# A change to a kernel

A Trainium2 kernel in raw Bass. Each change is traced through the code before it is run; then its result is given, and at the end why.

## The inputs

From the reference program:

~~~python
D_MODEL = 1024
BATCH = 1
SEQ = 256
DEPTH = 2
HEAD_DIM = 128
QBLOCK = 128
A_HEADS = 4
A_KV_RANK = 256
IDX_HEADS = 4
IDX_DIM = 64
DSA_TOPK = 256
B_HEADS = 4
CMP_LEN = 32
CMP_STRIDE = 16
SEL_BLOCK = 64
N_SEL = 8
WINDOW = 512
C_HEADS = 8
NUM_BUCKETS = 32
MAX_DISTANCE = 128
D_FF = 2816
N_EXPERTS = 8
TOP_K = 2
EXPERT_FF = 3584
RMS_EPS = 1e-6
NEG_BIG = -1e30
N_EVEN = (DEPTH + 1) // 2
N_ODD = DEPTH // 2
EVEN_SPLITS = (A_HEADS * HEAD_DIM, A_KV_RANK, IDX_HEADS * IDX_DIM, IDX_DIM, IDX_HEADS,
               B_HEADS * HEAD_DIM, 6 * HEAD_DIM, 3 * B_HEADS)
EVEN_IN = sum(EVEN_SPLITS)
MIX_EVEN = (A_HEADS + B_HEADS) * HEAD_DIM
MIX_ODD = C_HEADS * HEAD_DIM
kernel_name = 'hybrid_dsa_nsa_stickbreak_moe'
_drawn_inputs = setup_inputs
def setup_inputs(seed: int = 0) -> dict:
    key = jax.random.key(seed)
    ks = jax.random.split(key, 32)
    f32 = jnp.float32
    def nrm(k, shape, scale):
        return jax.random.normal(k, shape, f32) * scale
    def gain(k, shape):
        return 1.0 + 0.02 * jax.random.normal(k, shape, f32)
    hd = HEAD_DIM
    return {
        'x': nrm(ks[0], (BATCH, SEQ, D_MODEL), 1.0),
        'rel_bias': nrm(ks[1], (NUM_BUCKETS, A_HEADS + B_HEADS), 0.2),
        'ev_norm_mix': gain(ks[2], (N_EVEN, D_MODEL)),
        'ev_w_in': nrm(ks[3], (N_EVEN, D_MODEL, EVEN_IN), D_MODEL ** -0.5),
        'ev_kv_norm': gain(ks[4], (N_EVEN, A_KV_RANK)),
        'ev_w_uk': nrm(ks[5], (N_EVEN, A_KV_RANK, hd), A_KV_RANK ** -0.5),
        'ev_w_uv': nrm(ks[6], (N_EVEN, A_KV_RANK, hd), A_KV_RANK ** -0.5),
        'ev_cmp_pos': nrm(ks[7], (N_EVEN, 2, CMP_LEN, hd), 0.02),
        'ev_cmp_w1': nrm(ks[8], (N_EVEN, 2, CMP_LEN * hd, hd), (CMP_LEN * hd) ** -0.5),
        'ev_cmp_w2': nrm(ks[9], (N_EVEN, 2, hd, hd), hd ** -0.5),
        'ev_w_out': nrm(ks[10], (N_EVEN, MIX_EVEN, D_MODEL), MIX_EVEN ** -0.5),
        'ev_norm_ffn': gain(ks[11], (N_EVEN, D_MODEL)),
        'ev_w_gate': nrm(ks[12], (N_EVEN, D_MODEL, D_FF), D_MODEL ** -0.5),
        'ev_w_up': nrm(ks[13], (N_EVEN, D_MODEL, D_FF), D_MODEL ** -0.5),
        'ev_w_down': nrm(ks[14], (N_EVEN, D_FF, D_MODEL), D_FF ** -0.5),
        'od_norm_mix': gain(ks[15], (N_ODD, D_MODEL)),
        'od_w_qkv': nrm(ks[16], (N_ODD, D_MODEL, 3 * MIX_ODD), D_MODEL ** -0.5),
        'od_w_out': nrm(ks[17], (N_ODD, MIX_ODD, D_MODEL), MIX_ODD ** -0.5),
        'od_norm_ffn': gain(ks[18], (N_ODD, D_MODEL)),
        'od_w_router': nrm(ks[19], (N_ODD, D_MODEL, N_EXPERTS), D_MODEL ** -0.5),
        'od_w_gate': nrm(ks[20], (N_ODD, N_EXPERTS, D_MODEL, EXPERT_FF), D_MODEL ** -0.5),
        'od_w_up': nrm(ks[21], (N_ODD, N_EXPERTS, D_MODEL, EXPERT_FF), D_MODEL ** -0.5),
        'od_w_down': nrm(ks[22], (N_ODD, N_EXPERTS, EXPERT_FF, D_MODEL), EXPERT_FF ** -0.5),
        'final_norm': gain(ks[23], (D_MODEL,)),
    }
def setup_inputs(seed=0):
    import zlib
    import numpy as np
    out = dict(_drawn_inputs(seed))
    spreads = {}
    factors = {'ev_kv_norm': 8.0,
     'ev_cmp_pos': 4.459,
     'od_norm_ffn': 2.718,
     'final_norm': 8.401,
     'od_norm_mix': 3.641}
    for name, (base, spread) in spreads.items():
        noise = np.random.default_rng([zlib.crc32(name.encode()), seed]).standard_normal(out[name].shape)
        drawn = base * np.exp(spread * noise) if base else spread * noise
        out[name] = __import__('jax').numpy.asarray(drawn.astype(out[name].dtype))
    for name, factor in factors.items():
        out[name] = (out[name] * factor).astype(out[name].dtype)
    return out
~~~

## The kernel

This version passes the check below. Parts that the changes do not touch are left out, as marked.

~~~python
from contextlib import ExitStack
import numpy as np
import concourse.bass as bass
from concourse import mybir
F32 = mybir.dt.float32
F32R = mybir.dt.float32r
ALU = mybir.AluOpType
ACT = mybir.ActivationFunctionType
AX = mybir.AxisListType
P = 128
SEQ = 256
D = 1024
KD = D // P
T = SEQ // P
HD = 128
# ... lines 16 to 21 left out
CMP_LEN, CMP_STRIDE = 32, 16
NCMP = (SEQ - CMP_LEN) // CMP_STRIDE + 1
NCP = NCMP + 1
# ... lines 25 to 27 left out
NE = 8
# ... lines 29 to 32 left out
SCALE = HD ** -0.5
W = 512
# ... lines 35 to 42 left out
UNIT = 2048
R = 6
# ... lines 45 to 50 stand in the diff
    half = NB // 2
    large = half + (np.log(np.maximum(dist, 1).astype(np.float32) / half)
# ... lines 53 to 73 left out
    for c, (_, w) in enumerate(MOE_CHUNKS):
# ... lines 75 to 91 left out
def build(nc, x_d, rel_bias, ev_norm_mix, ev_w_in, ev_kv_norm, ev_w_uk, ev_w_uv, ev_cmp_pos, ev_cmp_w1,
# ... lines 93 to 103 left out
    U_CMP = len(units)
# ... lines 105 to 107 left out
    U_WO = [0, 0]
    U_WO[0] = len(units)
# ... lines 110 to 113 left out
    U_FFN = len(units)
    gate_v, up_v = (w[0].rearrange("(k p) f -> p k f", k=KD) for w in (ev_w_gate, ev_w_up))
    for kind, c, q in ffn_order(FFN_CHUNKS):
# ... lines 117 to 120 left out
        else:
            v = gate_v if kind == "gate" else up_v
            ks = slice(4 * q, 4 * q + 4) if w == W else slice(0, KD)
# ... lines 124 to 130 stand in the diff
    U_MOE = len(units)
    moe_order, GATE_AT, UP_AT, DOWN_AT = moe_plan()
    PER = len(moe_order)
# ... lines 134 to 140 left out
    for n, (pieces, _, _) in enumerate(units):
# ... lines 142 to 147 left out
    def shape_of(n):
        if n < U_MOE:
            return units[n][1:]
        kind, c, _ = moe_order[(n - U_MOE) % PER]
# ... lines 152 to 167 left out
    with ExitStack() as ctx:
# ... lines 169 to 173 left out
        hi = sb("hi", [P, H, UNIT], F32R)
        lo = sb("lo", [P, H, UNIT], F32R)
        x = sb("x", [P, T, D])
        work = sb("work", [P, 4, D])
# ... lines 178 to 181 left out
        xT_hi = sb("xT_hi", [P, KD, SEQ], F32R)
        xT_lo = sb("xT_lo", [P, KD, SEQ], F32R)
        gain = sb("gain", [P, 2, D])
        arena_at = nc.sbuf_base
        sb("arena", [P, 2 * KD * SEQ])
        qT = nc.alloc_sbuf_tensor_at("qT", [P, 8, SEQ], F32, offset=arena_at)
        bias_kT = nc.alloc_sbuf_tensor_at("bias_kT", [P, 8, SEQ], F32, offset=arena_at + 4 * KD * SEQ)
        xT = nc.alloc_sbuf_tensor_at("xT", [P, KD, SEQ], F32, offset=arena_at)
# ... lines 190 to 201 left out
        ident = sb("ident", [P, P])
# ... lines 203 to 214 left out
        stat = sb("stat", [P, 8])
# ... lines 216 to 239 left out
        before = sb("before", [P, P])
# ... lines 241 to 249 left out
        root = sb("root", [P, 1])
        idle_sb = sb("idle_sb", [P, W], F32R)
        ps = ctx.enter_context(nc.psum_tensor("ps", [P, 8, W], F32))
# ... lines 253 to 259 left out
        v1 = kv[:, 0:T * D].rearrange("p (t d) -> p t d", t=T)
# ... lines 261 to 276 left out
        units_used = sem("units_used")
        x_loaded = [sem(f"x_loaded{t}") for t in range(T)]
        first_out_done = sem("first_out_done")
        gain_loaded = [sem(f"gain_loaded{i}") for i in range(5)]
# ... lines 281 to 284 left out
        var_ready = sem("var_ready")
        std_ready = sem("std_ready")
        xs_ready = sem("xs_ready")
        xT_done = sem("xT_done")
        xT_hi_ready = sem("xT_hi_ready")
# ... lines 290 to 297 left out
        proj_copied = sem("proj_copied")
# ... lines 299 to 331 left out
        x_added = sem("x_added")
        squares_done = sem("squares_done")
# ... lines 334 to 346 left out
        sums_copied = [sem(f"sums_copied{t}") for t in range(T)]
# ... lines 348 to 352 left out
        y_added = sem("y_added")
# ... lines 354 to 376 left out
        scatter_added = sem("scatter_added")
# ... lines 378 to 400 left out
        def key_bias(b):
            kind, t = BATCH[b]
            heads = slice(0, AH) if kind == "dsa" else slice(AH, AH + BH)
            if kind == "cmp":
                first = P * (1 - t) + CMP_LEN - 1
# ... lines 406 to 411 left out
        def out_bank(layer, t, n):
            return (2 * n if t else 3 + n) if layer == 0 else 6 - 2 * t + n
        def out_part(layer, u):
            return (u % 2, u // 2) if layer == 0 else (u // 2, u % 2)
        def batch_psum(b, n):
            if n > P:
                return score_psum(SCORE_BANK[b], n)
            return ps[:, SCORE_BANK[b], :].rearrange("p (h s) -> p h s", s=P)[:, :, 0:n]
        def probT_half(b):
# ... lines 421 to 426 stand in the diff
            a, b = shape_of(n)
# ... lines 428 to 432 left out
        def unit3(ring, n):
            a, b = shape_of(n)
            return unit(ring, n).rearrange("p (a b) -> p a b", a=a)
# ... lines 436 to 447 left out
        def dense_h(c):
# ... lines 449 to 457 stand in the diff
            return results[:, i, :]
# ... lines 459 to 462 left out
        def _(sp):
            for t in range(T):
                sp.dma_start(x[:, t, :], x_d[0, P * t:P * t + P, :]).then_inc(x_loaded[t], 16)
            for n, (pieces, a, b) in enumerate(units):
                if n >= R:
                    sp.wait_ge(lo_ready, n - R + 1)
                for src, d, cnt in pieces:
                    sp.dma_start(unit3(raw, n)[:, :, d:d + cnt], src).then_inc(raw_landed[n % R], 16)
# ... lines 471 to 486 left out
        gains = [ev_norm_mix[0], ev_norm_ffn[0], od_norm_mix[0], od_norm_ffn[0], final_norm]
        def row_to_all(row):
            return bass.AP(tensor=row.tensor, offset=row.offset, ap=[[0, P], [1, row.shape[0]]])
        @block.gpsimd
        def _(pool):
# ... lines 492 to 547 left out
            with pool.If(fits):
# ... lines 549 to 558 left out
                for i in range(2 * T):
                    pool.indirect_dma_start(result_row(i), None, result_d, bass.IndirectOffsetOnAxis(
# ... lines 561 to 567 stand in the diff
            def split(n, e=None):
                act.wait_ge(raw_landed[n % R], at(landed(n), e, 16 * PAIR // R))
                if n >= H:
                    act.wait_ge(units_used, at(frees_slot(n), e, PAIR))
                act.activation(unit(hi, n), unit(raw, n), ACT.Copy).then_inc(hi_ready, 1)
            def splits_to(n):
                while done[0] < n:
                    split(done[0])
                    done[0] += 1
            def norm_std(count, col=0):
# ... lines 578 to 601 stand in the diff
            act.dma_start(w2[:], ev_cmp_w2[0].rearrange("j p d -> p j d")).then_inc(small_loaded, 16)
            act.dma_start(kv_gain[:], row_to_all(ev_kv_norm[0])).then_inc(small_loaded, 16)
            act.dma_start(wr[:], od_w_router[0].rearrange("(k p) e -> p k e", k=KD)).then_inc(small_loaded, 16)
            act.dma_start(wr_gain[:], gains[3].rearrange("(k p) -> k p", k=KD)).then_inc(wr_gain_loaded, 16)
            act.dma_start(gain[:, 1, :], row_to_all(gains[1])).then_inc(gain_loaded[1], 16)
            splits_to(2)
            act.wait_ge(diag_done, 1)
            act.activation(diag_sb[:], ps[0:CH, 7, 0:SEQ + P], ACT.Copy).then_inc(diag_copied, 1)
            splits_to(H)
            def projected(n, ahead=2):
                splits_to(n + ahead)
                act.wait_ge(units_used, n)
            projected(2)
            act.activation(iqT, score_psum(0, SEQ)[:, 0:2, :], ACT.Copy).then_inc(proj_copied, 1)
# ... lines 616 to 693 left out
            act.activation(hid3, hid2, ACT.Exp, scale=-2.0 * (2.0 / np.pi) ** 0.5).then_inc(gelu_exp, 1)
# ... lines 695 to 698 left out
            act.activation(ckT[:, 0:NCMP], ps[:, CMP_BANK, 0:NCMP], ACT.Copy).then_inc(ckv_copied, 1)
            act.activation(cv[0:NCMP, :], ps[0:NCMP, CMP_BANK, HD:2 * HD], ACT.Copy).then_inc(ckv_copied, 1)
# ... lines 701 to 703 left out
            batch_probT(6)
# ... lines 705 to 711 stand in the diff
                def to(n):
                    splits_to(first + min(n, total))
# ... lines 714 to 719 left out
                for c, (g_end, u_end, d_end) in enumerate(ends):
                    w = chunks[c][1]
                    to(g_end + 2)
                    act.wait_ge(units_used, first + g_end)
                    for t in range(T):
# ... lines 725 to 727 left out
                        act.activation(work[:, 0, W * t:W * t + w], ps[:, 4 + (4 * c + t) % 3, 0:w], ACT.Silu)\
                            .then_inc(silu_done, 1)
# ... lines 730 to 744 stand in the diff
                if b >= 2:
                    act.wait_ge(sticks_done, b - 1)
                zt = score_psum(4 + 2 * (b % 2), n)
# ... lines 748 to 767 stand in the diff
                copy_probT(NBATCH + b, P * (t + 1), 0)
                if b + 2 < NSTICK:
                    sigmoids(b + 2)
# ... lines 771 to 773 left out
            act.activation(root[:], root[:], ACT.Sqrt)
            act.wait_ge(var_ready, VARS[3])
# ... lines 776 to 782 stand in the diff
            act.wait_ge(sum_ready, 2)
            act.activation(work[:, 0, :], x[:, 0, :], ACT.Square, accum_out=stat[:, 0:1]).then_inc(squares_done, 1)
            act.wait_ge(var_ready, VARS[3] + 1)
            act.activation(stat[:, 2:3], stat[:, 0:1], ACT.Sqrt).then_inc(std_ready, 1)
# ... lines 787 to 792 left out
            def gathered_high(e):
                for b in range(2):
                    act.wait_ge(gathered, 2 * e + b + 1)
                    act.activation(xg_hi[:, 4 * b:4 * b + 4, :], ps[:, 4 + b, :].rearrange("p (k s) -> p k s", k=4),
                                   ACT.Copy).then_inc(xg_hi_ready, 1)
            def y_copy(e):
                act.wait_ge(units_used, first_of(e + 1))
                if e:
                    act.wait_ge(y_stored, 16 * e)
                act.activation(y_out, ps[:, 0:2, :].rearrange("p a n -> p (a n)"), ACT.Copy).then_inc(y_copied, 1)
            def silu(e, c):
                w = MOE_CHUNKS[c][1]
                act.wait_ge(units_used, first_of(e) + UP_AT[c])
                if e or c:
                    act.wait_ge(g_h_done, NCH * e + c)
                act.activation(work[:, 0, 0:w], ps[:, 4:4 + w // W, :].rearrange("p a n -> p (a n)"), ACT.Silu)\
                    .then_inc(g_silu_done, 1)
            def g_hT_high(e, s):
# ... lines 811 to 822 stand in the diff
                done[0] = U_MOE + HM
# ... lines 824 to 857 left out
                act.activation(root[:], root[:], ACT.Sqrt)
                act.wait_ge(y_half_done, 1)
                act.wait_ge(y_stored, 16 * (NE - 1))
# ... lines 861 to 869 stand in the diff
                        while done[0] < min(k + 3, stop):
                            split(U_MOE + done[0], i)
                            done[0] += 1
                    for ep in range(2):
                        for c, (_, w) in enumerate(MOE_CHUNKS):
                            used(PER * ep + UP_AT[c])
                            act.wait_ge(units_used, at(first_of(ep) + UP_AT[c], i, PAIR))
# ... lines 877 to 890 left out
                with act.Fori(0, NE // 2 - 1) as i:
# ... lines 892 to 898 stand in the diff
            def link(ins):
                chain[0] += 1
                ins.then_inc(dve_chain, 1)
                dve.wait_ge(dve_chain, chain[0])
# ... lines 903 to 907 left out
            def splits_to(n):
                while done[0] < n:
                    split(done[0])
                    done[0] += 1
            def mean_square(i, t):
                dve.tensor_scalar(stat[:, t:t + 1], stat[:, t:t + 1], 1.0 / D, EPS, ALU.mult, ALU.add)\
                    .then_inc(var_ready, 1)
            def norm_first(i):
                t = TILES[i][0]
                link(dve.tensor_tensor_reduce(work[:, t, :], x[:, t, :], x[:, t, :], 1.0, 0.0, ALU.mult, ALU.add,
                                              stat[:, t:t + 1]))
                mean_square(i, t)
            def norm_tile(i, n):
                t = TILES[i][n]
                dve.wait_ge(std_ready, VARS[i] + n)
                link(dve.reciprocal(stat[:, 2 + t:3 + t], stat[:, 2 + t:3 + t]))
# ... lines 924 to 941 stand in the diff
            for part, fill in ((rlog, TAKEN), (rtop, TAKEN), (rgate, 0.0), (rpick, 0.0), (rplace, 0.0)):
                dve.memset(part[:], fill)
            dve.memset(blk[:, 4 * CMP_LEN * NCP:].bitcast(F32), 0.0)
# ... lines 945 to 954 stand in the diff
            dve.tensor_scalar(small[:, :, 0:4], small[:, :, 0:4], 0.5, None, ALU.mult).then_inc(small_copied, 1)
# ... lines 956 to 958 left out
            dve.tensor_tensor(wr[:], wr[:], gain_of, ALU.mult).then_inc(wr_ready, 1)
# ... lines 960 to 1112 left out
            normalise(7)
# ... lines 1114 to 1145 stand in the diff
                total = len(ffn_order(chunks))
                def to(n):
                    splits_to(first + min(n, total))
# ... lines 1149 to 1155 left out
                for c, (g_end, u_end, d_end) in enumerate(ends):
# ... lines 1157 to 1161 left out
                    dve.wait_ge(units_used, first + u_end)
                    for t in range(T):
# ... lines 1164 to 1166 left out
                            dve.wait_ge(hT_done, i - T + 1)
# ... lines 1168 to 1197 stand in the diff
                if b >= 2:
# ... lines 1199 to 1202 left out
                for h in range(4):
                    ins = dve.tensor_tensor_scan(pt[:, h, 0:n - 1][:, ::-1], lt[:, h, 1:n][:, ::-1],
                                                 ones[:, 0:n - 1], 1.0, ALU.mult, ALU.mult)
# ... lines 1206 to 1214 stand in the diff
                if b and b + 1 < NSTICK:
# ... lines 1216 to 1218 left out
            def add_half(t, n):
                xs = x[:, t, W * n:W * n + W]
                return dve.tensor_tensor(xs, xs, ps[:, out_bank(1, t, n), :], ALU.add)
            splits_to(U_WO[1] + 4)
            dve.wait_ge(units_used, U_WO[1] + 2)
            add_half(1, 0)
            add_half(0, 0)
            dve.wait_ge(first_out_done, 3)
            add_half(1, 1).then_inc(sum_ready, 1)
            dve.wait_ge(sum_ready, 1)
            norm_first(3)
# ... lines 1230 to 1236 stand in the diff
            norm_tile(3, 1)
# ... lines 1238 to 1265 left out
            def add_scattered(i, e):
                dve.wait_ge(scattered, i + 1)
                t = scatter_tile(i, e)
                xs = x[:, t, W * (i % 2):W * (i % 2) + W]
# ... lines 1270 to 1312 left out
            def gates_soft():
# ... lines 1314 to 1316 left out
                link(dve.tensor_tensor(gt, rexp[:], rpick[:, :, 0:NE], ALU.mult))
                link(dve.tensor_reduce(rsum[:], gt, AX.X, ALU.add))
# ... lines 1319 to 1335 stand in the diff
            before_branch, chain_at = done[0], chain[0]
# ... lines 1337 to 1441 left out
        def _(pe):
            def take(n, e=None):
                pe.wait_ge(lo_ready, at(n + 1, e, PAIR))
            def three(out, s_hi, s_lo, m_hi, m_lo, start, stop):
                pe.matmul(out, s_hi, m_hi, start=start, stop=False, skip_group_check=True)
                pe.matmul(out, s_hi, m_lo, start=False, stop=False, skip_group_check=True)
                return pe.matmul(out, s_lo, m_hi, start=False, stop=stop, skip_group_check=True)
            def project_T(first, blocks, bank, extra=None, norm=None, parts=(0, 1)):
                for q in parts:
                    n = first + q
                    take(n)
                    if norm is not None:
                        features(norm, q)
                    wh, wl = unit3(hi, n), unit3(lo, n)
                    for i in range(blocks):
                        out = ps[:, bank + i // 2, SEQ * (i % 2):SEQ * (i % 2) + SEQ]
                        cols = slice(P * i, P * i + P)
                        for k in range(4):
                            ins = three(out, wh[:, k, cols], wl[:, k, cols], xT_hi[:, 4 * q + k, :],
                                        xT_lo[:, 4 * q + k, :], q == 0 and k == 0 and i % 2 == 0, q == 1 and k == 3)
                    if extra:
                        c0, cn = extra
                        for t in range(T):
                            out = ps[:, bank + (blocks - 1) // 2, SEQ + cn * t:SEQ + cn * t + cn]
                            for k in range(4):
                                ts = slice(P * t, P * t + P)
                                ins = three(out, xT_hi[:, 4 * q + k, ts], xT_lo[:, 4 * q + k, ts],
                                            wh[:, k, c0:c0 + cn], wl[:, k, c0:c0 + cn], False, q == 1 and k == 3)
                    ins.then_inc(units_used, 1)
            def project(first, banks, parts=(0, 1)):
                for q in parts:
                    n = first + q
                    take(n)
                    wh, wl = unit3(hi, n), unit3(lo, n)
                    for t in range(T):
                        ts = slice(P * t, P * t + P)
                        for k in range(4):
                            ins = three(ps[:, banks[t], :], xT_hi[:, 4 * q + k, ts], xT_lo[:, 4 * q + k, ts],
                                        wh[:, k, :], wl[:, k, :], q == 0 and k == 0, q == 1 and k == 3)
                    ins.then_inc(units_used, 1)
            def transpose_tile(i, n):
                t = TILES[i][n]
                pe.wait_ge(xs_ready, 2 * i + n + 1)
# ... lines 1485 to 1491 stand in the diff
            def tile_features(i, n, q):
                pe.wait_ge(xT_ready, 4 * i + 2 * n + q + 1)
            def keep_busy(count, bank):
                for _ in range(count):
                    pe.matmul(ps[:, bank, :], idle_sb[:, 0:P], idle_sb[:], start=True, stop=True)
# ... lines 1497 to 1534 left out
            def compress(i):
# ... lines 1536 to 1539 left out
                wh, wl = unit3(hi, U_CMP + i), unit3(lo, U_CMP + i)
# ... lines 1541 to 1661 left out
            batch_values(7)
# ... lines 1663 to 1669 stand in the diff
                ends = bounds(chunks)
                cu = chunk_units(chunks)
# ... lines 1672 to 1677 left out
                def gate_or_up(c, i0, start_n):
                    w = chunks[c][1]
                    nk = UNIT // w
                    for q in range(cu[c][0]):
                        n = first + start_n + q
                        take(n)
                        wh, wl = unit3(hi, n), unit3(lo, n)
                        for t in range(T):
# ... lines 1686 to 1688 left out
                            ts = slice(P * t, P * t + P)
# ... lines 1690 to 1704 left out
                def down(c, start_n):
                    w = chunks[c][1]
                    pe.wait_ge(hT_ready, T * c + T)
                    for q in range(cu[c][1]):
                        n = first + start_n + q
                        take(n)
                        wh, wl = unit3(hi, n), unit3(lo, n)
                        for t in range(T):
                            ts = slice(P * t, P * t + P)
# ... lines 1714 to 1720 left out
                            if t == 0 and c == len(chunks) - 1 and q == cu[c][1] - 1:
                                ins.then_inc(first_out_done, 1)
                        ins.then_inc(units_used, 1)
                def first_gate():
                    for n in range(T):
                        ts = slice(P * n, P * n + P)
                        for q in range(2):
                            take(first + q)
                            tile_features(1, n, q)
# ... lines 1730 to 1741 stand in the diff
                    else:
# ... lines 1743 to 1745 left out
                    gate_or_up(c, 2, g_end)
# ... lines 1747 to 1767 stand in the diff
                for h in range(4):
                    hd = 4 * g + h
                    ins = pe.matmul(out[:, h, :], qT[:, hd, P * t:P * t + P], bias_kT[:, hd, 0:n], start=True, stop=True)
# ... lines 1771 to 1778 stand in the diff
                if b == 0:
                    pe.wait_ge(proj_copied, 13)
# ... lines 1781 to 1814 left out
            for t in TILES[3]:
                pe.wait_ge(sums_copied[t], 2)
                for k in range(KD):
# ... lines 1818 to 1824 stand in the diff
            pe.matmul(ps[:, 6, 16:24], before[:], pk[0], start=True, stop=True)
            pe.matmul(ps[:, 6, 24:32], before[:], pk[1], start=True, stop=False)
# ... lines 1827 to 1833 stand in the diff
                    pe.wait_ge(g_silu_done, NCH * e)
                    for k in range(KD):
# ... lines 1836 to 1858 left out
            def columns(e, base, c, bank, q):
# ... lines 1860 to 1863 left out
                wh, wl = unit3(hi, n), unit3(lo, n)
# ... lines 1865 to 1881 left out
            def down(e, c, *numbers):
                for q in numbers:
# ... lines 1884 to 1888 left out
                    wh, wl = unit3(hi, n), unit3(lo, n)
# ... lines 1890 to 1912 left out
            def pick_rows(e):
# ... lines 1914 to 1916 left out
                for t in range(T):
                    ins = pe.matmul(ps[:, 6, SEQ:SEQ + 1], place[:, t, :], token_id[:, t:t + 1],
# ... lines 1919 to 1925 stand in the diff
                    pe.wait_ge(xg_ready, 2 * e + 2)
# ... lines 1927 to 1960 left out
            with pe.Else():
# ... lines 1962 to 1965 left out
                with pe.Fori(0, NE // 2) as i:
                    for ep in range(2):
                        def dense_columns(c, base):
                            w = MOE_CHUNKS[c][1]
                            nk = UNIT // w
                            for q in range(KD // nk):
                                n = first_of(ep) + base + q
                                take(n, i)
                                wh, wl = unit3(hi, n), unit3(lo, n)
# ... lines 1975 to 2035 left out
~~~

## The check

Each version is built for the chip and then run in the instruction-level simulator with its race detector on. The run must end, and the outputs must be finite and agree with the reference within bounds. A version can fail by a data race, a semaphore race, a deadlock, NaN or inf, wrong values, a read of memory that it has not written, or a refusal by the build. The simulator fills memory that was never written with NaN and refuses most reads of bytes that still belong to an earlier tile.

## Change 1, to the kernel above

~~~diff
--- before.py
+++ after.py
@@ -45,6 +45,7 @@
 H = 3
 HM = 4
 FFN_CHUNKS = [(f, min(W, FF - f)) for f in range(0, FF, W)]
+QKV_ORDER = [4, 0, 1, 2, 3, 5]
 MOE_CHUNKS = [(0, W)] + [(f, 2 * W) for f in range(W, EFF, 2 * W)]
 def bucket_rows():
     dist = np.arange(SEQ)
@@ -124,7 +125,7 @@
             units.append(([(v[:, ks, f:f + w], 0, w)], UNIT // w, w))
     U_QKV = len(units)
     qkv_v = od_w_qkv[0].rearrange("(k p) n -> p k n", k=KD)
-    for g in range(3 * D // W):
+    for g in QKV_ORDER:
         units += k_units(qkv_v, [(W * g, 0, W)], W)
     U_WO[1] = len(units)
     units += out_units(od_w_out[0])
@@ -421,6 +422,7 @@
             return 1 if b in (1, 7) else 0
         def score_psum(first, n):
             return ps[:, first:first + 2, :].rearrange("p a (h s) -> p (a h) s", s=SEQ)[:, :, 0:n]
+        QKV_BANK = [4, 0, 2, 6, 4, 0]
         STICK = [(1, 0), (1, 1), (0, 0), (0, 1)]
         NSTICK = len(STICK)
         def unit(ring, n):
@@ -449,9 +451,11 @@
             return hd if c % 2 else work[:, 2:4, :]
         VARS = [1, 4, 6, 8, 10]
         STORES = [(1, 0, D), (0, 0, W), (0, W, W)]
-        TILES = [(0, 1), (0, 1), (0, 1), (1, 0)]
-        def xT_bank(t, b):
-            return ps[:, 2 * t + b, :].rearrange("p (k s) -> p k s", k=4)
+        TILES = [(0, 1), (0, 1), (0, 1), (1, 0), (1, 0)]
+        def turned(i, t, b):
+            return (1, 5)[b] if i == 1 and t == 0 else 2 * t + b
+        def xT_bank(i, t, b):
+            return ps[:, turned(i, t, b), :].rearrange("p (k s) -> p k s", k=4)
         def xT_part(part, t, b):
             return part[:, 4 * b:4 * b + 4, P * t:P * t + P]
         def result_row(i):
@@ -561,7 +565,6 @@
                         ap=rslot_id[:, i // 2, i % 2:i % 2 + 1], axis=0)).then_inc(results_landed[i], 16)
         @block.scalar
         def _(act):
-            act.dma_start(gain[:, 0, :], row_to_all(gains[0])).then_inc(gain_loaded[0], 16)
             act.dma_start(rel_sb[:], rel_bias).then_inc(buckets_loaded, 16)
             act.dma_start(bucket_sb[:], buckets_d).then_inc(buckets_loaded, 16)
             done = [0]
@@ -578,24 +581,29 @@
                 act.activation(root[:], root[:], ACT.Sqrt)
                 act.wait_ge(var_ready, count)
                 act.activation(stat[:, col + 2:col + 4], stat[:, col:col + 2], ACT.Sqrt).then_inc(std_ready, 1)
-            def norm_std_tiles(i, loaded):
-                act.activation(root[:], root[:], ACT.Sqrt)
-                for n, t in enumerate(TILES[i]):
-                    if n:
-                        act.wait_ge(*loaded)
-                        act.activation(work[:, t, :], x[:, t, :], ACT.Square, accum_out=stat[:, t:t + 1])\
-                            .then_inc(squares_done, 1)
-                    act.wait_ge(var_ready, VARS[i] + n)
-                    act.activation(stat[:, 2 + t:3 + t], stat[:, t:t + 1], ACT.Sqrt).then_inc(std_ready, 1)
-            def xT_high(i):
-                for n, t in enumerate(TILES[i]):
-                    for b in range(2):
-                        act.wait_ge(xT_done, 4 * i + 2 * n + b + 1)
-                        act.activation(xT_part(xT_hi, t, b), xT_bank(t, b), ACT.Copy).then_inc(xT_hi_ready, 1)
+            def xT_high(i, n):
+                t = TILES[i][n]
+                for b in range(2):
+                    act.wait_ge(xT_done, 4 * i + 2 * n + b + 1)
+                    act.activation(xT_part(xT_hi, t, b), xT_bank(i, t, b), ACT.Copy).then_inc(xT_hi_ready, 1)
+            def tile_root(i, n):
+                t = TILES[i][n]
+                act.wait_ge(var_ready, VARS[i] + n)
+                act.activation(stat[:, 2 + t:3 + t], stat[:, t:t + 1], ACT.Sqrt).then_inc(std_ready, 1)
+            def tile_squares(i, n, *whole):
+                t = TILES[i][n]
+                act.wait_ge(*whole)
+                act.activation(work[:, t, :], x[:, t, :], ACT.Square, accum_out=stat[:, t:t + 1]).then_inc(squares_done, 1)
             act.wait_ge(ones_ready, 1)
-            norm_std_tiles(0, (x_loaded[1], 16))
+            act.activation(root[:], root[:], ACT.Sqrt)
+            act.wait_ge(x_loaded[0], 16)
+            act.dma_start(gain[:, 0, :], row_to_all(gains[0])).then_inc(gain_loaded[0], 16)
+            tile_root(0, 0)
+            tile_squares(0, 1, x_loaded[1], 16)
+            tile_root(0, 1)
+            for n in range(T):
+                xT_high(0, n)
             splits_to(1)
-            xT_high(0)
             act.dma_start(pos_sb[:], ev_cmp_pos[0].rearrange("j l d -> l j d")).then_inc(small_loaded, 16)
             act.dma_start(wuk[:], ev_w_uk[0].rearrange("(k p) d -> p k d", k=2)).then_inc(small_loaded, 16)
             act.dma_start(wuv[:], ev_w_uv[0].rearrange("(k p) d -> p k d", k=2)).then_inc(small_loaded, 16)
@@ -705,7 +713,14 @@
             batch_probT(7)
             batch_heads(6)
             batch_heads(7)
+            splits_to(U_FFN + 1)
+            act.activation(root[:], root[:], ACT.Sqrt)
+            tile_root(1, 0)
             splits_to(U_FFN + H - 1)
+            xT_high(1, 0)
+            tile_squares(1, 1, x_added, 1)
+            tile_root(1, 1)
+            xT_high(1, 1)
             def ffn(chunks, first):
                 ends = bounds(chunks)
                 total = len(ffn_order(chunks))
@@ -730,15 +745,18 @@
                     if c:
                         hT_high(c - 1, 1)
                     to(d_end + 2)
+                    if c == len(chunks) - 1:
+                        splits_to(first + total + 1)
                     hT_high(c, 0)
                 hT_high(len(chunks) - 1, 1)
-                to(total)
-            norm_std_tiles(1, (x_added, 1))
-            xT_high(1)
             ffn(FFN_CHUNKS, U_FFN)
             splits_to(U_QKV + 2)
-            norm_std_tiles(2, (x_added, 2))
-            xT_high(2)
+            act.activation(root[:], root[:], ACT.Sqrt)
+            tile_root(2, 0)
+            xT_high(2, 0)
+            tile_squares(2, 1, x_added, 2)
+            tile_root(2, 1)
+            xT_high(2, 1)
             def sigmoids(b):
                 n = P * (STICK[b][0] + 1)
                 act.wait_ge(z_done, b + 1)
@@ -748,20 +766,21 @@
                 act.activation(logit_tile(b, n), zt, ACT.Sigmoid, scale=-1.0).then_inc(rest_ready, 1)
                 act.activation(zt, zt, ACT.Sigmoid).then_inc(beta_ready, 1)
             act.activation(root[:], root[:], ACT.Sigmoid)
-            for g in range(6):
-                if g >= 4:
-                    sigmoids(g - 4)
-                splits_to(U_QKV + 2 * g + 4)
-                act.wait_ge(units_used, U_QKV + 2 * g + 2)
+            for i, g in enumerate(QKV_ORDER):
+                if i == 5:
+                    sigmoids(0)
+                    sigmoids(1)
+                splits_to(U_QKV + 2 * i + 4)
+                act.wait_ge(units_used, U_QKV + 2 * i + 2)
                 if g < 2:
-                    act.activation(qT[:, 4 * g:4 * g + 4, :], score_psum(2 * g, SEQ), ACT.Copy, scale=SCALE)\
+                    act.activation(qT[:, 4 * g:4 * g + 4, :], score_psum(QKV_BANK[i], SEQ), ACT.Copy, scale=SCALE)\
                         .then_inc(proj_copied, 1)
                 elif g < 4:
-                    act.activation(bias_kT[:, 4 * g - 8:4 * g - 4, :], score_psum(2 * g, SEQ), ACT.Copy)\
+                    act.activation(bias_kT[:, 4 * g - 8:4 * g - 4, :], score_psum(QKV_BANK[i], SEQ), ACT.Copy)\
                         .then_inc(proj_copied, 1)
                 else:
-                    act.activation(v1[:, :, W * (g - 4):W * (g - 4) + W], ps[:, 2 * g - 8:2 * g - 6, :], ACT.Copy)\
-                        .then_inc(proj_copied, 1)
+                    act.activation(v1[:, :, W * (g - 4):W * (g - 4) + W], ps[:, QKV_BANK[i]:QKV_BANK[i] + 2, :],
+                                   ACT.Copy).then_inc(proj_copied, 1)
             splits_to(U_WO[1] + H)
             for b in range(NSTICK):
                 t, g = STICK[b]
@@ -776,7 +795,7 @@
             act.activation(stat[:, 3:4], stat[:, 1:2], ACT.Sqrt).then_inc(std_ready, 1)
             def copy_sums(t, b):
                 act.wait_ge(sums_turned, 2 * (1 - t) + b + 1)
-                act.activation(xT_part(xT, t, b), xT_bank(t, b), ACT.Copy).then_inc(sums_copied[t], 1)
+                act.activation(xT_part(xT, t, b), xT_bank(3, t, b), ACT.Copy).then_inc(sums_copied[t], 1)
             copy_sums(1, 0)
             copy_sums(1, 1)
             copy_sums(0, 0)
@@ -811,12 +830,11 @@
                 act.wait_ge(g_hT_done, NSUB * e + s + 1)
                 act.activation(hT_hi[:, :, hT_slot(NSUB * e + s)], ps[:, 7, :].rearrange("p (j q) -> p j q", q=P),
                                ACT.Copy).then_inc(g_hT_hi_ready, 1)
-            def last_norm_std(added):
-                act.wait_ge(*added)
-                act.activation(work[:, 1, :], x[:, 1, :], ACT.Square, accum_out=stat[:, 1:2]).then_inc(squares_done, 1)
-                for n, (t, _, _) in enumerate(STORES[0:T]):
-                    act.wait_ge(var_ready, VARS[4] + n)
-                    act.activation(stat[:, 2 + t:3 + t], stat[:, t:t + 1], ACT.Sqrt).then_inc(std_ready, 1)
+            def last_norm_std(added, *whole):
+                tile_squares(4, 0, added, whole[0])
+                tile_root(4, 0)
+                tile_squares(4, 1, added, whole[1])
+                tile_root(4, 1)
             act.wait_ge(normed_stored, 16)
             fits = few(act)
             with act.If(fits):
@@ -861,9 +879,10 @@
                 act.activation(y_hi[:, 0:W], ps[:, 0, :], ACT.Copy).then_inc(y_hi_ready, 1)
                 act.wait_ge(units_used, U_END)
                 act.activation(y_hi[:, W:D], ps[:, 1, :], ACT.Copy).then_inc(y_hi_ready, 1)
-                last_norm_std((scatter_added, 2))
+                last_norm_std(scatter_added, 2, 4)
             with act.Else():
-                xT_high(3)
+                for n in range(T):
+                    xT_high(3, n)
                 def dense_pair(i, stop):
                     done = [HM]
                     def used(k):
@@ -892,7 +911,7 @@
                     dense_pair(i, PAIR + HM)
                 dense_pair(NE // 2 - 1, PAIR)
                 act.activation(root[:], root[:], ACT.Sqrt)
-                last_norm_std((y_added, NE + 1))
+                last_norm_std(y_added, NE + 1, NE + 1)
         @block.vector
         def _(dve):
             chain = [0]
@@ -924,18 +943,14 @@
                 dve.wait_ge(gain_loaded[i], 16)
                 dve.scalar_tensor_tensor(out=work[:, t, :], in0=x[:, t, :], scalar=stat[:, 2 + t:3 + t],
                                          in1=gain[:, i % 2, :], op0=ALU.mult, op1=ALU.mult).then_inc(xs_ready, 1)
-            def norm_rest(i, first_low=False):
-                norm_tile(i, 0)
+            def second_mean(i):
                 dve.wait_ge(squares_done, i + 1)
                 mean_square(i, TILES[i][1])
-                if first_low:
-                    xT_low(i, 0)
-                norm_tile(i, 1)
             def xT_low(i, n):
                 t = TILES[i][n]
                 for b in range(2):
                     dve.wait_ge(xT_hi_ready, 4 * i + 2 * n + b + 1)
-                    dve.tensor_tensor(xT_part(xT_lo, t, b), xT_bank(t, b), xT_part(xT_hi, t, b).bitcast(F32),
+                    dve.tensor_tensor(xT_part(xT_lo, t, b), xT_bank(i, t, b), xT_part(xT_hi, t, b).bitcast(F32),
                                       ALU.subtract).then_inc(xT_ready, 1)
             dve.memset(idle_sb[:].bitcast(F32), 0.0).then_inc(idle_ready, 1)
             dve.memset(root[:], 1.0)
@@ -945,10 +960,12 @@
             dve.memset(ones[:], 1.0).then_inc(ones_ready, 1)
             dve.wait_ge(x_loaded[0], 16)
             norm_first(0)
-            norm_rest(0)
-            splits_to(1)
+            norm_tile(0, 0)
+            second_mean(0)
+            norm_tile(0, 1)
             xT_low(0, 0)
             xT_low(0, 1)
+            splits_to(1)
             splits_to(4)
             dve.wait_ge(proj_copied, 2)
             link(dve.tensor_copy(small[:], ps[:, 1, SEQ:SEQ + 32].rearrange("p (t n) -> p t n", t=T)))
@@ -1114,32 +1131,22 @@
             splits_to(U_WO[0] + 3)
             batch_heads(6)
             batch_heads(7)
-            def add_out(layer, i):
-                splits_to(U_WO[layer] + 4)
-                if layer:
-                    dve.wait_ge(units_used, U_WO[layer] + 2)
-                    for t in (1, 0):
-                        xs = x[:, t, 0:W]
-                        link(dve.tensor_tensor(xs, xs, ps[:, out_bank(layer, t, 0), :], ALU.add))
-                dve.wait_ge(first_out_done, 1 + 2 * layer)
-                for n, t in enumerate(TILES[i]):
-                    if n and layer == 0:
-                        splits_to(U_FFN + 1)
-                    if n:
-                        dve.wait_ge(units_used, U_WO[layer] + 4)
-                    if layer == 0:
-                        xs = x[:, t, 0:W]
-                        link(dve.tensor_tensor(xs, xs, ps[:, out_bank(layer, t, 0), :], ALU.add))
-                    xs = x[:, t, W:D]
-                    ins = dve.tensor_tensor(xs, xs, ps[:, out_bank(layer, t, 1), :], ALU.add)
-                    if n:
-                        ins.then_inc(x_added, 1)
-                    else:
-                        link(ins)
-                        norm_first(i)
-            add_out(0, 1)
-            norm_rest(1, first_low=True)
+            def add_first_out(t):
+                xs = x[:, t, 0:W]
+                dve.tensor_tensor(xs, xs, ps[:, out_bank(0, t, 0), :], ALU.add)
+                xs = x[:, t, W:D]
+                return dve.tensor_tensor(xs, xs, ps[:, out_bank(0, t, 1), :], ALU.add)
+            splits_to(U_FFN + 1)
+            dve.wait_ge(first_out_done, 1)
+            link(add_first_out(0))
+            norm_first(1)
+            norm_tile(1, 0)
+            dve.wait_ge(units_used, U_WO[0] + 4)
+            add_first_out(1).then_inc(x_added, 1)
+            xT_low(1, 0)
             splits_to(U_FFN + H - 1)
+            second_mean(1)
+            norm_tile(1, 1)
             xT_low(1, 1)
             def ffn(chunks, first):
                 ends = bounds(chunks)
@@ -1168,30 +1175,29 @@
                         dve.tensor_tensor(work[:, 1, W * t:W * t + w], work[:, 0, W * t:W * t + w],
                                           ps[:, 4 + (4 * c + 2 + t) % 3, 0:w], ALU.mult).then_inc(h_done, 1)
                     to(d_end + 2)
+                    if c == len(chunks) - 1:
+                        splits_to(first + total + 1)
                     hT_low(c, 0)
                 hT_low(len(chunks) - 1, 1)
-                to(total)
-                splits_to(U_QKV + 1)
-                dve.wait_ge(first_out_done, 2)
-                for t in range(T):
-                    if t:
-                        dve.wait_ge(units_used, first + total)
-                    for n in range(2):
-                        xs = x[:, t, W * n:W * n + W]
-                        ins = dve.tensor_tensor(xs, xs, ps[:, 2 * t + n, :], ALU.add)
-                        if t and n == 0:
-                            ins.then_inc(y_added, 1)
-                    if t:
-                        ins.then_inc(x_added, 1)
-                    else:
-                        link(ins)
-                        norm_first(2)
+            def add_down(t):
+                for n in range(2):
+                    xs = x[:, t, W * n:W * n + W]
+                    ins = dve.tensor_tensor(xs, xs, ps[:, 2 * t + n, :], ALU.add)
+                    if t and n == 0:
+                        ins.then_inc(y_added, 1)
+                return ins
             ffn(FFN_CHUNKS, U_FFN)
-            norm_rest(2)
-            splits_to(U_QKV + 1)
+            splits_to(U_QKV + 2)
+            dve.wait_ge(first_out_done, 2)
+            link(add_down(0))
+            norm_first(2)
+            norm_tile(2, 0)
+            dve.wait_ge(units_used, U_QKV)
+            add_down(1).then_inc(x_added, 1)
             xT_low(2, 0)
+            second_mean(2)
+            norm_tile(2, 1)
             xT_low(2, 1)
-            splits_to(U_QKV + H - 1)
             def sticks(b):
                 t, g = STICK[b]
                 n = P * (t + 1)
@@ -1206,9 +1212,8 @@
                 link(ins)
                 dve.wait_ge(beta_ready, b + 1)
                 dve.tensor_tensor(pt, beta, pt, ALU.mult).then_inc(sticks_done, 1)
-            splits_to(U_QKV + 10)
+            splits_to(U_QKV + 12)
             sticks(0)
-            splits_to(U_QKV + 12)
             sticks(1)
             splits_to(U_WO[1] + H)
             for b in range(NSTICK):
@@ -1230,7 +1235,7 @@
             dve.wait_ge(units_used, U_WO[1] + 4)
             add_half(0, 1).then_inc(sum_ready, 1)
             dve.wait_ge(sums_turned, 4)
-            dve.tensor_copy(xT_part(xT, 0, 1), xT_bank(0, 1)).then_inc(sums_copied[0], 1)
+            dve.tensor_copy(xT_part(xT, 0, 1), xT_bank(3, 0, 1)).then_inc(sums_copied[0], 1)
             norm_tile(3, 0)
             dve.wait_ge(squares_done, 4)
             mean_square(3, 0)
@@ -1319,17 +1324,14 @@
                 link(dve.reciprocal(rsum[:], rsum[:]))
                 link(dve.tensor_tensor(gt, gt, rsum[:].unsqueeze(2).broadcast_to([P, T, NE]), ALU.mult))
             def last_norm():
-                dve.wait_ge(squares_done, 5)
-                mean_square(4, 1)
-                link(dve.tensor_tensor_reduce(work[:, 0, :], x[:, 0, :], x[:, 0, :], 1.0, 0.0, ALU.mult, ALU.add,
-                                              stat[:, 0:1]))
-                mean_square(4, 0)
                 dve.wait_ge(gain_loaded[4], 16)
-                for t, first, n in STORES:
-                    if first == 0:
-                        dve.wait_ge(std_ready, VARS[4] + 1 - t)
+                for n, (t, first, width) in enumerate(STORES):
+                    if n < T:
+                        dve.wait_ge(squares_done, 5 + n)
+                        mean_square(4, t)
+                        dve.wait_ge(std_ready, VARS[4] + n)
                         link(dve.reciprocal(stat[:, 2 + t:3 + t], stat[:, 2 + t:3 + t]))
-                    part = slice(first, first + n)
+                    part = slice(first, first + width)
                     dve.scalar_tensor_tensor(out=work[:, t, part], in0=x[:, t, part], scalar=stat[:, 2 + t:3 + t],
                                              in1=gain[:, 0, part], op0=ALU.mult, op1=ALU.mult).then_inc(out_ready, 1)
             fits = few(dve)
@@ -1485,7 +1487,7 @@
                 for b in range(2):
                     for k in range(4):
                         f = P * (4 * b + k)
-                        ins = pe.transpose(ps[:, 2 * t + b, P * k:P * k + P], work[:, t, f:f + P], ident[:])
+                        ins = pe.transpose(ps[:, turned(i, t, b), P * k:P * k + P], work[:, t, f:f + P], ident[:])
                     ins.then_inc(xT_done, 1)
             def features(i, q):
                 pe.wait_ge(xT_ready, 4 * i + q + 3)
@@ -1663,7 +1665,6 @@
             for t in range(T):
                 for u in (2, 3):
                     project_out(0, u, t)
-            keep_busy(5, 6)
             transpose_tile(1, 0)
             keep_busy(4, 6)
             def ffn(chunks, first):
@@ -1730,12 +1731,12 @@
                             wh, wl = unit3(hi, first + q), unit3(lo, first + q)
                             for kk in range(4):
                                 k = 4 * q + kk
+                                if n == 0 and k == KD - 2:
+                                    transpose_tile(1, 1)
                                 ins = three(ps[:, 4 + n, :], xT_hi[:, k, ts], xT_lo[:, k, ts], wh[:, kk, :],
                                             wl[:, kk, :], k == 0, k == KD - 1)
                             if n:
                                 ins.then_inc(units_used, 1)
-                            elif q == 0:
-                                transpose_tile(1, 1)
                 for c, (g_end, u_end, d_end) in enumerate(ends):
                     if c:
                         gate_or_up(c, 0, g_end - cu[c][0])
@@ -1747,21 +1748,37 @@
                     if c:
                         down(c - 1, u_end)
                     transpose_h(c, 0)
+                last_up = 4 + (4 * (len(chunks) - 1) + 2) % 3
+                keep_busy(4, last_up)
                 transpose_h(len(chunks) - 1, 1)
+                keep_busy(3, last_up)
                 down(len(chunks) - 1, ends[-1][2])
             ffn(FFN_CHUNKS, U_FFN)
-            keep_busy(12, 5)
+            keep_busy(6, 7)
             transpose_tile(2, 0)
-            keep_busy(3, 5)
-            transpose_tile(2, 1)
-            keep_busy(5, 5)
-            for g in range(4):
-                project_T(U_QKV + 2 * g, 4, 2 * g, norm=2 if g == 0 else None)
+            keep_busy(4, 7)
+            for n in range(T):
+                ts = slice(P * n, P * n + P)
+                for q in range(2):
+                    take(U_QKV + q)
+                    tile_features(2, n, q)
+                    wh, wl = unit3(hi, U_QKV + q), unit3(lo, U_QKV + q)
+                    for k in range(4):
+                        if n == 0 and q == 1 and k == 2:
+                            transpose_tile(2, 1)
+                        ins = three(ps[:, QKV_BANK[0] + n, :], xT_hi[:, 4 * q + k, ts], xT_lo[:, 4 * q + k, ts],
+                                    wh[:, k, :], wl[:, k, :], q == 0 and k == 0, q == 1 and k == 3)
+                    if n:
+                        ins.then_inc(units_used, 1)
+            for i in range(1, 5):
+                if i == 4:
+                    pe.wait_ge(proj_copied, 8)
+                project_T(U_QKV + 2 * i, 4, QKV_BANK[i])
             def stick_scores(b):
                 t, g = STICK[b]
                 n = P * (t + 1)
                 if b == 0:
-                    pe.wait_ge(proj_copied, 11)
+                    pe.wait_ge(proj_copied, 12)
                 if b >= 2:
                     pe.wait_ge(sticks_done, b - 1)
                 out = score_psum(4 + 2 * (b % 2), n)
@@ -1771,8 +1788,7 @@
                 ins.then_inc(z_done, 1)
             stick_scores(0)
             stick_scores(1)
-            project(U_QKV + 8, (0, 1))
-            project(U_QKV + 10, (2, 3))
+            project(U_QKV + 10, (0, 1))
             for b in range(NSTICK):
                 t, g = STICK[b]
                 n = P * (t + 1)
@@ -1818,7 +1834,7 @@
                     ins = pe.matmul(ps[:, 6, NE * t:NE * t + NE], xT[:, k, P * t:P * t + P], wr[:, k, :],
                                     start=(k == 0), stop=(k == KD - 1))
                 ins.then_inc(logit_done, 1)
-            keep_busy(7, 5)
+            keep_busy(4, 5)
             pe.wait_ge(picks_ready, 1)
             pe.wait_ge(iota_ready, 4)
             pk = [rpick[:, t, 0:NE] for t in range(T)]
@@ -1827,7 +1843,7 @@
             pe.matmul(ps[:, 6, 24:32], ones[:, 0:P], pk[0], start=False, stop=True)
             pe.matmul(ps[:, 6, 32:40], ones[:, 0:P], pk[0], start=True, stop=False)
             pe.matmul(ps[:, 6, 32:40], ones[:, 0:P], pk[1], start=False, stop=True).then_inc(places_done, 1)
-            keep_busy(5, 5)
+            keep_busy(2, 5)
             def gather(e):
                 if e:
                     pe.wait_ge(rows_landed, 16 * e)
@@ -1919,7 +1935,7 @@
                                     start=(t == 0), stop=(t == T - 1))
                 ins.then_inc(picked_done, 1)
             gather(0)
-            keep_busy(8, 7)
+            keep_busy(6, 7)
             fits = few(pe)
             with pe.If(fits):
                 for e in range(NE):
~~~

### Trace

1. Hunks in order.
- `QKV_ORDER` reorders the QKV units: g=4,0,1,2,3,5.
- `QKV_BANK = [4, 0, 2, 6, 4, 0]`. `TILES` gains row 4. `turned` moves norm 1 tile 0 to banks 1 and 5.
- ACT: the gain 0 DMA is later. `xT_high`, `tile_root` and `tile_squares` are per tile. Early splits run past the FFN. QKV copies use the new order, with both sigmoids before i=5. `last_norm_std` squares both tiles.
- DVE: `add_out` becomes `add_first_out`, the FFN tail becomes `add_down`, and sticks and `last_norm` change.
- PE: `transpose_tile(1,1)` moves, `keep_busy` counts and banks change, the first QKV group is tile by tile, and proj_copied waits are 8 and 12.

2. Start. ACT passes ones_ready, waits x_loaded[0], loads gain 0, then does root 0, squares 1, root 1, the four `xT_high` copies and split 0. DVE does norm_first, norm_tile(0,0) (std_ready 1), second_mean (squares_done 1), norm_tile(0,1) (std_ready 2), xT_low, then split 0. Could ACT wait for split 0? xT_done comes from transposes gated by xs_ready 1 and 2, which DVE gives without any split. No cycle. `gain_loaded[0]` guards the gain read.

3. Layer 0 output. `out_bank(0,t,n)`: tile 0 in banks 3 and 4, tile 1 in 0 and 2. DVE now issues norm_tile(1,0) before add_first_out(1), so transpose_tile(1,0) may land while banks 0 and 2 are unread. It writes `(1, 5)[b]`, so neither is touched. Earlier attention readers of 1 and 5 are in left-out lines; PE issues the transpose after every project_out, and the head copies feed those.
   Tile 1 goes to banks 2 and 3: bank 3 was read by add_first_out(0), bank 2 by add_first_out(1). Norm_tile(1,1) follows squares_done 2, which follows x_added 1. Ordered.

4. DVE reads after its own writes. In add_first_out(0) only the second add is linked, then norm_first reads all of x[:,0,:]. The Vector queue is strict FIFO by the Trainium skill's PSUM page, and the link waits for the later instruction's completion. One question: is the earlier add complete too? The skill also describes a pipeline drain before the next op, so the later completion covers the first. For tile 1, squares_done 2 separates add from scale.

5. Splits there. DVE `splits_to(U_FFN + 1)` comes before first_out_done 1. With H=3, unit U_FFN needs unit U_WO[0]+1 released, units_used U_WO[0]+2. The printed PE loop uses u=2,3 last, so u=0,1 come before it, in left-out lines. That does not depend on DVE's add. Unit U_FFN+1 needs U_WO[0]+3, which arrives before DVE's already met wait for +4; ACT reaches it from PE's loop as well.

6. First gate. n=0,q=0: take(U_FFN), xT_ready 5. q=1: take(U_FFN+1), xT_ready 6; DVE gives both through xT_low(1,0) and `splits_to(U_FFN + H - 1)`, before second_mean. At k=6 PE transposes tile 1, waiting xs_ready 4. ACT gets there: xT_high(1,0), squares, root (std_ready 5). No cycle.
   Does n=1 overwrite bank 5, holding tile 0's second half? Its first matmul waits `tile_features(1,1,0)`, xT_ready 7, after DVE's reads of bank 5 (6), themselves after ACT's. Bank 4's old sum was read before xs_ready 3. Transposes to 2 and 3 clear has_written bits only in those banks, so the open group in bank 4 survives.

7. FFN end, c=5, w=256. Gate banks 4+20%3=6 and 4+21%3=4; up banks 5 and 6. last_up=4+22%3=5. keep_busy(4,5) follows transpose_h(5,0), which needs h from tile 0, whose multiply is the reader of bank 5. Tile 1's up is in bank 6. Closed, with transpose_h's own wait left out.
   Extra split U_QKV needs units_used U_QKV-2. The last down has one unit, U_QKV-1; down(4) uses U_QKV-3 and U_QKV-2. Down(4) needs hT of chunk 4: ACT prints `hT_high(c - 1, 1)` before the split, and DVE's matching line is left out. Available without the new split.
   keep_busy(6,7) uses bank 7; any hT readers finished by the hT_ready wait before the last down.

8. Norm 2. DVE splits through U_QKV+1, needing units_used U_QKV-1, met before the last down. Then first_out_done 2, add_down(0) on banks 0,1, norm, units_used U_QKV, add_down(1) on banks 2,3. Transpose(2,0) writes 0,1 after xs_ready 5; transpose(2,1) writes 2,3 after xs_ready 6. ACT squares into work[:,1,:] after x_added 2, when PE's h reads are done.

9. QKV by hand. i=0: V half in banks 4,5, previous readers closed with h_done. n=0 consumes xT_ready 9 and 10, n=1 consumes 11 and 12; units_used rises only at n=1, once per q, giving U_QKV+1 and +2. xT_ready 12 also closes every read of banks 0 to 3, so i=1 (0,1) and i=2 (2,3) are free. i=3 takes 6,7.
   Counts: the old stick wait 11 followed four copies, so seven precede. i=0 gives 8, matching `pe.wait_ge(proj_copied, 8)` before i=4 rewrites 4,5. i=4 gives 12, matching sticks. i=5 writes 0,1, copied at 9, and gives 13, matching the kept wait.
   Layout: g=4 is project style, bank per tile, copied as `ps[:, 4:6, :]` to v1 columns 0..511. g=5 likewise from 0,1. q and k use score_psum of their banks. Correct.

10. Deadlock around i=5. ACT has split hi to U_QKV+12 before sigmoids(0); DVE splits lo to +12 before sticks(0), the last needing units_used U_QKV+9, given by i=4. PE issues both stick scores without i=5. Closed.

11. Final norm. TILES[4]=(1,0) matches STORES; squares_done 5,6, var_ready 10,11, std_ready 10,11 agree with VARS. Work[:,0,:] is written by ACT, then by DVE after 6. ACT needs x[:,0,:] complete: `scatter_added` 4 and `y_added` NE+1. The increments are in left-out lines. Old value 2 covered tile 1's two halves; 4 fits one increment per half, if tile 0's adds increment too. Not provable from the print.

12. Old two-argument xT_bank calls in printed lines all carry i now; xT_bank(3,0,1) keeps banks 2t+b. Shorter keep_busy runs carry no ordering.

13. No fault was found. The riskiest new access is the first-gate write of bank 5 over the turned tile, closed by `tile_features(1, n, q)`. The remaining risk is the unseen scatter_added count, which would hang if tile 0's adds did not increment. The forecast is a pass.

Verdict before the run: it passes the check (chance of passing: 79 in 100).

### Result

The version passed the check.

## Why change 1 passed

A near version failed with a data race:

~~~text
PsumBankConflict: PSUM bank conflict (core 0): DVE READ(ps) and the earlier PE WRITE(ps) both use PSUM bank 0, partitions 0-31, and nothing orders them: the earlier instruction is PE instruction #796 and engine DVE is only synchronized with PE instructions through #792.
Prior Instruction I-7073 :  PE Matmult out=[dt.float32@ps_set+384:[[4096, 128], [1, 128]]] in=[dt.float32@ident_set:[[128, 128], [1, 128]], dt.float32@work_set+384:[[4096, 128], [1, 128]]] start_tensor_calc=True stop_tensor_calc=True is_transpose=True tile_size=(128, 128) tile_position=(0, 0)  update:S[xT_done]++1
[cut]
~~~

From that version to this one (the hunks that bear on the fault; 2 others are left out):

~~~diff
--- before.py
+++ after.py
@@ -453,6 +453,8 @@
         STORES = [(1, 0, D), (0, 0, W), (0, W, W)]
         TILES = [(0, 1), (0, 1), (0, 1), (1, 0), (1, 0)]
-        def xT_bank(t, b):
-            return ps[:, 2 * t + b, :].rearrange("p (k s) -> p k s", k=4)
+        def turned(i, t, b):
+            return (1, 5)[b] if i == 1 and t == 0 else 2 * t + b
+        def xT_bank(i, t, b):
+            return ps[:, turned(i, t, b), :].rearrange("p (k s) -> p k s", k=4)
         def xT_part(part, t, b):
             return part[:, 4 * b:4 * b + 4, P * t:P * t + P]
@@ -584,5 +586,5 @@
                 for b in range(2):
                     act.wait_ge(xT_done, 4 * i + 2 * n + b + 1)
-                    act.activation(xT_part(xT_hi, t, b), xT_bank(t, b), ACT.Copy).then_inc(xT_hi_ready, 1)
+                    act.activation(xT_part(xT_hi, t, b), xT_bank(i, t, b), ACT.Copy).then_inc(xT_hi_ready, 1)
             def tile_root(i, n):
                 t = TILES[i][n]
@@ -949,5 +951,5 @@
                 for b in range(2):
                     dve.wait_ge(xT_hi_ready, 4 * i + 2 * n + b + 1)
-                    dve.tensor_tensor(xT_part(xT_lo, t, b), xT_bank(t, b), xT_part(xT_hi, t, b).bitcast(F32),
+                    dve.tensor_tensor(xT_part(xT_lo, t, b), xT_bank(i, t, b), xT_part(xT_hi, t, b).bitcast(F32),
                                       ALU.subtract).then_inc(xT_ready, 1)
             dve.memset(idle_sb[:].bitcast(F32), 0.0).then_inc(idle_ready, 1)
@@ -1486,5 +1488,5 @@
                     for k in range(4):
                         f = P * (4 * b + k)
-                        ins = pe.transpose(ps[:, 2 * t + b, P * k:P * k + P], work[:, t, f:f + P], ident[:])
+                        ins = pe.transpose(ps[:, turned(i, t, b), P * k:P * k + P], work[:, t, f:f + P], ident[:])
                     ins.then_inc(xT_done, 1)
             def features(i, q):
~~~

The tightest place is the second residual add of layer 0. DVE now runs `norm_tile(1, 0)` before `add_first_out(1)`, so `xs_ready` lets PE start `transpose_tile(1, 0)` while tile 1's sums still sit in banks 0 and 2 (`2 * n if t`). `return (1, 5)[b] if i == 1 and t == 0 else 2 * t + b` sends those transposes to banks 1 and 5.

In the near version they went to banks 0 and 1. The message shows a PE transpose with `update:S[xT_done]++1` at offset 384, the k=3 slice of bank 0, as PE #796. DVE's read of bank 0 is synchronized only through #792. The reader is likely the first add of `add_first_out(1)`, whose wait `units_used, U_WO[0] + 4` covers the projection and not the four transposes after it. The message names neither that add nor that wait.

The rule is in the message and in the Trainium skill's PSUM page: two engines on one bank and quadrant must be ordered.

The moved half in bank 5 is safe, because the first gate for tile 1 waits on `tile_features(1, n, q)`, `xT_ready` 7, after both reads of bank 5 (6). Tile 1's own transposes use banks 2 and 3 after both adds.

On a chip. No chip run of this version is shown, and a pass in the simulator leaves that open.

The trace in hindsight. The forecast was right. Step 3 decided it and names the hazard that the near version met; step 13 ranks the bank 5 write first instead, a milder risk.

Step 4 gives the wrong reason in "describes a pipeline drain before the next op, so the later completion covers the first": the conclusion holds, but the drain does not carry it. The Trainium skill's Vector page says that the drain is not a data-visibility fence; there a semaphore or one intervening DVE op protects the read. Here the second add intervenes and is linked.

Steps 5, 7, 9 and 11 rest partly on left-out lines: project_out order, `transpose_h` waits, the `h_done` closure and the `scatter_added` increments. The pass settles these for the simulated path only; which side of `fits` ran is not printed, so step 11's counts stay open for the side not run.

To carry over. When an engine's norm is moved ahead of its remaining PSUM adds, list the banks still unread and check that the transposes which the norm releases write none of them.
